# A change to a kernel

A Trainium2 kernel in raw Bass. Each change is traced through the code before it is run; then its result is given, and at the end why.

## The inputs

From the reference program:

~~~python
D_MODEL = 1024
BATCH = 1
SEQ = 1024
DEPTH = 2
DEC_BATCH = 1
DEC_SEQ = 32
PAST_LEN = 512
CHUNK = 64
Q_BLOCK = 128
D_HEAD = 64
H_A = (D_MODEL // 2) // D_HEAD
B_WIDTH = D_MODEL // 2
G_B = 4
B_CHUNK = 128
H_C = (D_MODEL // 2) // D_HEAD
KV_C = max(1, H_C // 4)
H_IDX = 4
D_IDX = 64
TOPK_MAX = 256
D_D = D_MODEL // 2
CONV_W = 3
D_FF = 4 * D_MODEL
N_EVEN = (DEPTH + 1) // 2
N_ODD = DEPTH // 2
EPS = 1e-6
NEG = -1e30
EVEN_SPLITS = (H_A * D_HEAD, H_A * D_HEAD, H_A * D_HEAD, B_WIDTH, B_WIDTH)
ODD_SPLITS = (H_C * D_HEAD, KV_C * D_HEAD, KV_C * D_HEAD, H_IDX * D_IDX, D_IDX, H_IDX, D_D, D_D, D_D)
EVEN_IN = sum(EVEN_SPLITS)
ODD_IN = sum(ODD_SPLITS)
MIX_OUT = H_A * D_HEAD + B_WIDTH
kernel_name = 'hybrid_streaming_encoder_step'
_drawn_inputs = setup_inputs
def setup_inputs(seed: int = 0) -> dict:
    key = jax.random.key(seed)
    ks = iter(jax.random.split(key, 32))
    def nrm(shape, scale=1.0):
        return jax.random.normal(next(ks), shape, jnp.float32) * scale
    def gain(shape):
        return 1.0 + 0.05 * nrm(shape)
    return {
        'x_prompt': nrm((BATCH, SEQ, D_MODEL)),
        'x_sample': nrm((DEC_BATCH, DEC_SEQ, D_MODEL)),
        'cache_a_k': nrm((N_EVEN, DEC_BATCH, PAST_LEN, H_A, D_HEAD)),
        'cache_a_v': nrm((N_EVEN, DEC_BATCH, PAST_LEN, H_A, D_HEAD)),
        'cache_c_k': nrm((N_ODD, DEC_BATCH, PAST_LEN, KV_C, D_HEAD)),
        'cache_c_v': nrm((N_ODD, DEC_BATCH, PAST_LEN, KV_C, D_HEAD)),
        'cache_c_kidx': nrm((N_ODD, DEC_BATCH, PAST_LEN, D_IDX)),
        'state_d_conv': nrm((N_ODD, DEC_BATCH, CONV_W - 1, D_D)),
        'norm_mix_g': gain((DEPTH, D_MODEL)),
        'norm_ffn_g': gain((DEPTH, D_MODEL)),
        'w_in_even': nrm((N_EVEN, D_MODEL, EVEN_IN), D_MODEL ** -0.5),
        'gq_a': gain((N_EVEN, D_HEAD)),
        'gk_a': gain((N_EVEN, D_HEAD)),
        'g_b': gain((N_EVEN, B_WIDTH)),
        'ws_b': nrm((N_EVEN, G_B, B_CHUNK, B_CHUNK), B_CHUNK ** -0.5),
        'bs_b': gain((N_EVEN, G_B, B_CHUNK)),
        'w_out_even': nrm((N_EVEN, MIX_OUT, D_MODEL), MIX_OUT ** -0.5),
        'w_in_odd': nrm((N_ODD, D_MODEL, ODD_IN), D_MODEL ** -0.5),
        'gq_c': gain((N_ODD, D_HEAD)),
        'gk_c': gain((N_ODD, D_HEAD)),
        'conv_w_d': nrm((N_ODD, CONV_W, D_D), CONV_W ** -0.5),
        'w_out_odd': nrm((N_ODD, MIX_OUT, D_MODEL), MIX_OUT ** -0.5),
        'w_ffn1': nrm((DEPTH, D_MODEL, D_FF), D_MODEL ** -0.5),
        'w_ffn2': nrm((DEPTH, D_FF, D_MODEL), D_FF ** -0.5),
    }
def setup_inputs(seed=0):
    import zlib
    import numpy as np
    out = dict(_drawn_inputs(seed))
    spreads = {}
    factors = {'gq_a': 4.208, 'gq_c': 8.0}
    for name, (base, spread) in spreads.items():
        noise = np.random.default_rng([zlib.crc32(name.encode()), seed]).standard_normal(out[name].shape)
        drawn = base * np.exp(spread * noise) if base else spread * noise
        out[name] = __import__('jax').numpy.asarray(drawn.astype(out[name].dtype))
    for name, factor in factors.items():
        out[name] = (out[name] * factor).astype(out[name].dtype)
    return out
~~~

## The kernel

This version passes the check below. Parts that the changes do not touch are left out, as marked.

~~~python
from contextlib import ExitStack
import concourse.bass as bass
from concourse import mybir
F32 = mybir.dt.float32
F32R = mybir.dt.float32r
BF16 = mybir.dt.bfloat16
I32 = mybir.dt.int32
ALU = mybir.AluOpType
ACT = mybir.ActivationFunctionType
P = 128
D = 1024
KT = D // P
TP, TS = 1024, 32
NT = TP + TS
NTT = 9
NCH, CH = 3, NT // 3
FF = 4096
PAST = 512
PT = PAST // P
HD = 64
NH = 8
EPS = 1e-6
NEG = -1e30
SC_UP = 2.0 ** 24
BIG = 2.0 ** 100
QC = 512
UN = 2048
EQ, EK, EV, EU, EVB = 0, 4, 8, 12, 16
OQ, OK, OV, OKI, OB, OC, OH = 0, 4, 5, 8, 9, 13, 17
NZ = 21
ODD_UNITS = [(896, 196), (768, 128), (0, 256), (256, 256), (512, 256),
             (1604, 256), (1860, 256), (2116, 256), (2372, 256), (1092, 256), (1348, 256)]
U_EIN, U_EOUT, U_F0, U_OIN, U_OOUT, U_F1 = 0, 10, 14, 46, 57, 61
J_N0 = 0
J_EIN = 1
E_UNITS = [0, 2, 4, 7, 9, 11, 13, 16, 22, 25]
E_COLS = [2048, 2304, 1536, 1792, 0, 256, 512, 768, 1024, 1280]
E_SVB, E_SQ, E_RQ, E_SK, E_RK = 6, 15, 18, 24, 27
J_EOUT = J_EIN + 31
J_F0 = J_EOUT + 8
J_OI = J_F0 + 160
J_OIN = J_OI + 3
J_OS = J_OIN + 10
J_OR = J_OIN + 15
J_OOUT = J_OIN + 24
J_F1 = J_OOUT + 8
NCHUNK = FF // 256
TOPK = 256
TOPK_S = (PAST + TS) // 4
SCORE0 = [0, 0, 0] + [sum(P * (b + 1) for b in range(2, n)) for n in range(3, 9)]
SC_S = sum(P * (b + 1) for b in range(2, 8))
def tok(i):
    return i * P, (P if i < 8 else TS)
def build_encoder(nc, dram):
    ctx = ExitStack()
    with ctx:
        base = (nc.sbuf_base + 31) // 32 * 32
        def at(name, offset, shape, dtype=F32):
            return nc.alloc_sbuf_tensor_at(name, shape, dtype, offset=base + offset)
        def sem(name):
            return ctx.enter_context(nc.semaphore(name))
        ZB = NT * 4
        o_z = 0
        o_h = o_z + NZ * ZB
        o_w = o_h + 2 * KT * ZB
        o_e = o_w + 6 * UN * 4
        o_f = o_e + (SC_S + PAST + TS) * 4
        Z = at("Z", o_z, [P, NZ, NT])
        xT = at("xT", o_z, [P, KT, NT])
        hid = at("hid", o_h + 4 * ZB, [P, 2, 2, 2, NT], F32R)
        rbuf = at("rbuf", o_h + 12 * ZB, [P, 2, NT])
        hz = at("hz", o_z + KT * ZB, [P, 6, 2, NT], F32R)
        sqt = at("sqt", o_z + 20 * ZB, [P, NT])
        h = at("h", o_h, [P, KT, 2, NT], F32R)
        stage = at("stage", o_w, [P, 2, UN])
        w_sp = at("w_sp", o_w + 2 * UN * 4, [P, 2, 2, UN], F32R)
# ... lines 77 to 88 left out
        G_MIX, G_FFN, G_QA, G_KA, G_VB, G_QC, G_KC, G_CW = 0, 16, 32, 33, 34, 38, 39, 40
# ... lines 90 to 110 left out
        PS = ctx.enter_context(nc.psum_tensor("PS", [P, 8, 512], F32))
        def psz(j):
            s = 3 * (j % 2)
            return PS[:, s:s + 3, 0:CH]
        def tri3(a):
            return a.rearrange("p (c n) -> p c n", c=NCH)
        spill = nc.dram_tensor("x_spill", [P, KT * NT], F32).ap()
        w_stage = [sem("w_stage0"), sem("w_stage1")]
        w_hi_done = sem("w_hi_done")
        w_split = sem("w_split")
        job_done = sem("job_done")
        set_free = [sem("set_free0"), sem("set_free1")]
# ... lines 123 to 150 left out
            def __init__(self, eng, s):
                self.eng, self.s, self.n, self.loop = eng, s, 0, 0
            def link(self, ins):
                self.mark(ins)
                self.sync()
            def mark(self, ins):
                self.n += 1
                ins.then_inc(self.s, 1)
            def sync(self):
                self.eng.wait_ge(self.s, self.n + self.loop)
            def begin(self, i, per):
                self.loop, self.first, self.per = i * per, self.n, per
            def end(self, times):
                assert self.n == self.first + self.per
                self.n, self.loop = self.first + self.per * times, 0
        def evacuated(eng, j, dj2=0):
            eng.wait_ge(set_free[j % 2], j // 2 + 1 + dj2)
        def out_start(eng, dst, src, **kw):
            eng.dma_start(dst, src, **kw).then_inc(out_dma, 16)
            outs[0] += 1
        def tile_ready(eng, blk, k):
            eng.wait_ge(h_ready, 8 * blk + k + 1)
        def gemm_tile(pe, j, slot, nk, wcol, wstep, m, rhs, dj2=0, blk=None, between=None, at_k=5, ks=range(KT)):
            if j >= 2:
                pe.wait_ge(set_free[j % 2], j // 2 + dj2)
            out = psz(j)
            for i, k in enumerate(ks[:nk]):
                if between is not None and i == at_k:
                    between()
                if blk is not None:
                    tile_ready(pe, blk, i)
                for n, (a, b) in enumerate(((0, 0), (0, 1), (1, 0))):
                    lhs = w_sp[:, slot, a, k * wstep + wcol:k * wstep + wcol + m]
                    for c in range(NCH):
                        mm = pe.matmul(out[0:m, c, :], lhs, rhs(k, b)[:, c * CH:(c + 1) * CH],
                                       start=(i == 0 and n == 0), stop=(i == nk - 1 and n == 2))
            mm.then_inc(job_done, 1)
        def ffn_h(k, b):
            return hz[:, k, b, :] if k < 6 else h[:, k - 6, b, :]
        def gemm_in_unit(pe, u, j, widths=(P, P), du=0, dj2=0, blk=None, rhs=lambda k, b: h[:, k, b, :]):
            pe.wait_ge(w_split, u + 1 + du)
            for t, m in enumerate(widths):
                gemm_tile(pe, j + t, u % 2, KT, t * P, 256, m, rhs, dj2,
                          blk if t == 0 else None)
        def pe_ffn(pe, u0, j0, blkh, c0, times):
            pe.wait_ge(w_split, u0 + 1)
            gemm_tile(pe, j0, u0 % 2, KT, 0, 256, P, ffn_h, blk=blkh)
            pe.wait_ge(ss_add, 7 * times)
            for b in range(2):
# ... lines 200 to 202 left out
            pe.matmul(PS[:, 6, 0:TS], ones[:, :], rstd[:, TP:NT], start=True, stop=True).then_inc(ss_done, 1)
            gemm_tile(pe, j0 + 1, u0 % 2, KT, P, 256, P, ffn_h)
            def chunk(c, first_up=True, du=0, dj2=0, dh=0):
                u, j = u0 + 2 * c + 1, j0 + 2 + 10 * c
                if first_up:
                    gemm_in_unit(pe, u, j, du=du, dj2=dj2, rhs=ffn_h)
                    u, j = u + 1, j + 2
                pe.wait_ge(w_split, u + 1 + du)
                pe.wait_ge(hid_ready, c0 + 2 * c + 2 + dh)
                for m in range(KT):
                    gemm_tile(pe, j + m, u % 2, 2, m * P, D, P, lambda k, b: hid[:, c % 2, k, b, :], dj2)
            with pe.Fori(0, 7) as i:
                for c in range(2):
# ... lines 216 to 223 left out
            def up(c, dj2=0, dt=0):
                j = j0 if c == 0 else j0 + 2 + 10 * (c - 1)
                for t in range(2):
                    n = c0 + 2 * c + t
                    evacuated(act, j + t, dj2)
                    x = rbuf[:, t, :]
                    act.activation(x, x, ACT.Square).then_inc(s_done, 1)
                    act.wait_ge(s_done, n + 1 + dt)
                    act.activation(hid[:, c % 2, t, 0, :], x, ACT.Copy).then_inc(hhi_done, 1)
# ... lines 233 to 237 left out
        def dve_ffn(dve, ch, j0, c0, times, last=True):
            dve.wait_ge(rt_done, 3 * times)
            ch.link(dve.reciprocal(rstd[:, :], rstd[:, :]))
            def low(c, t, dt=0):
                dve.wait_ge(hhi_done, c0 + 2 * c + t + 1 + dt)
                dve.tensor_tensor(hid[:, c % 2, t, 1, :], rbuf[:, t, :], hid[:, c % 2, t, 0, :].bitcast(F32),
                                  ALU.subtract).then_inc(hid_ready, 1)
            def up(c, dj2=0, dj=0, dt=0, last=True):
                j = j0 if c == 0 else j0 + 2 + 10 * (c - 1)
                for t in range(2):
                    dve.wait_ge(job_done, j + t + 1 + dj)
                    dve.scalar_tensor_tensor(tri3(rbuf[:, t, :]), psz(j + t), 0.0, tri3(rstd[:, :]), ALU.max,
                                             ALU.mult).then_inc(set_free[(j + t) % 2], 1)
                    if t == 0 or last:
                        low(c, t, dt)
            def down(c, dj2=0, dj=0, dt=0, low_of=None):
                j = j0 + 2 + 10 * c + (2 if c < 15 else 0)
                for m in range(KT):
                    dve.wait_ge(job_done, j + m + 1 + dj)
                    dve.tensor_tensor(tri3(xT[:, m, :]), psz(j + m), tri3(xT[:, m, :]),
                                      ALU.add).then_inc(set_free[(j + m) % 2], 1)
                    if m == 0 and low_of is not None:
                        low(low_of, 1, dt)
# ... lines 261 to 269 left out
        def x_tile_ready(eng, n, m):
            if n == 0:
                eng.wait_ge(xT_ready, NTT)
            else:
                evacuated(eng, {1: J_EOUT, 2: J_F0 + 152, 3: J_OOUT, 4: J_F1 + 152}[n] + m)
        NBLK = [0, 2, 3, 5]
        GAIN = [G_MIX, G_FFN, G_MIX + 8, G_FFN + 8]
        def act_pre_ffn(act, n):
            for k in range(KT):
                x_tile_ready(act, n, k)
                if k == 0:
# ... lines 281 to 289 left out
        def dve_pre_ffn(dve, n, j0):
            dve.wait_ge(x_back, 16 * (n // 2 + 1))
            for k in range(KT):
                dve.wait_ge(job_done, j0 + k + 1)
                dve.tensor_tensor(tri3(xT[:, k, :]), psz(j0 + k), tri3(xT[:, k, :]),
# ... lines 295 to 307 left out
        def act_x_sums(act):
# ... lines 309 to 316 left out
            act.wait_ge(vmix, 16)
            for k in range(KT):
                act.activation(h[:, k, 0, :], xT[:, k, :], ACT.Copy, scale=gv[:, G_MIX + k:G_MIX + k + 1]).then_inc(hi_done, 1)
                if k == 3:
# ... lines 321 to 325 left out
        def dve_x_lo(dve, ch):
            for k in range(KT):
                dve.wait_ge(hi_done, k + 1)
                dve.scalar_tensor_tensor(h[:, k, 1, :], xT[:, k, :], gv[:, G_MIX + k:G_MIX + k + 1],
                                         h[:, k, 0, :].bitcast(F32), ALU.mult, ALU.subtract).then_inc(h_ready, 1)
                if k == 4:
                    dve_x_diag(dve, ch)
        def dve_x_diag(dve, ch):
            dve.wait_ge(xss_done, NTT + 1)
            ch.link(dve.reciprocal(xss[:, 0, :], xss[:, 1, :]))
            for i in range(NTT):
                dve.tensor_scalar(diag[:, i, :], ident[:, :], xss[:, 0, i:i + 1], None, ALU.mult).then_inc(xd_done, 1)
        def pe_x_spread(pe):
            pe.wait_ge(xd_done, NTT)
            d = diag[:, :, :].rearrange("p i n -> p (i n)")
            for c in range(NCH):
                mm = pe.matmul(psz(J_N0)[:, c, :], ones[:, :], d[:, c * CH:(c + 1) * CH], start=True, stop=True)
            mm.then_inc(job_done, 1)
# ... lines 344 to 346 left out
        def act_n2(act):
            def high(k):
                act.activation(h[:, k, 0, :], xT[:, k, :], ACT.Copy, scale=gv[:, G_MIX + 8 + k:G_MIX + 9 + k]).then_inc(hi_done, 1)
            for k in range(KT):
                if k == 7:
                    act.wait_ge(job_done, J_F0 + 160)
# ... lines 353 to 367 left out
            def add(m):
                j = J_F0 + 152 + m
                dve.wait_ge(job_done, j + 1)
                dve.tensor_tensor(tri3(xT[:, m, :]), psz(j), tri3(xT[:, m, :]), ALU.add).then_inc(set_free[j % 2], 1)
            def low(k):
                dve.wait_ge(hi_done, 25 + N2_KS.index(k))
                dve.scalar_tensor_tensor(h[:, k, 1, :], xT[:, k, :], gv[:, G_MIX + 8 + k:G_MIX + 9 + k],
                                         h[:, k, 0, :].bitcast(F32), ALU.mult, ALU.subtract).then_inc(h_ready, 1)
            def square(k):
                dve.wait_ge(sq_done, 8 + k + 1)
                if k >= 2:
                    dve.wait_ge(n2_sq, k - 1)
                dve.tensor_tensor(rstd[:, :], Z[:, N2_SQ, :] if k == 1 else rstd[:, :], Z[:, N2_SQ + k, :],
                                  ALU.add).then_inc(n2_sq, 1)
# ... lines 382 to 402 left out
        def pe_n2_spread(pe):
            pe.wait_ge(n2_sq, 7)
            for b in range(2):
                pe.matmul(PS[:, 6 + b, :], ones[:, :], rstd[:, 512 * b:512 * b + 512], start=True,
                          stop=True).then_inc(n2_sum, 1)
        def pe_n2_tail(pe):
            pe.wait_ge(n2_root, 1)
            pe.matmul(PS[:, 6, 0:TS], ones[:, :], rstd[:, TP:NT], start=True, stop=True).then_inc(n2_sum, 1)
        def act_mix(act, b, slots, done, count, stored, bytes_):
            act.wait_ge(done, count)
            act.wait_ge(stored, bytes_)
            if b == 4:
                act.wait_ge(y_done, 28)
            for k, s in enumerate(slots):
                act.activation(h[:, k, 0, :], Z[:, s, :], ACT.Copy).then_inc(hi_done, 1)
            act.wait_ge(h_ready, 8 * b + 8)
            act.dma_start(xT[:, :, :].rearrange("p k n -> p (k n)"), spill).then_inc(x_back, 16)
        def dve_mix(dve, b, slots):
            for k, s in enumerate(slots):
                dve.wait_ge(hi_done, 8 * b + k + 1)
                dve.tensor_tensor(h[:, k, 1, :], Z[:, s, :], h[:, k, 0, :].bitcast(F32),
                                  ALU.subtract).then_inc(h_ready, 1)
        def pe_outproj(pe, u0, j0, b):
            for s in range(4):
                gemm_in_unit(pe, u0 + s, j0 + 2 * s, blk=b if s == 0 else None)
# ... lines 428 to 431 left out
        def act_squares(act, s0, sq0, cnt):
            for t in range(cnt):
                act.activation(Z[:, sq0 + t, :], Z[:, s0 + t, :], ACT.Square).then_inc(zsq, 1)
        def act_root(act, r, j, cnt):
            act.wait_ge(job_done, j + 1)
            act.activation(tri3(r[0:32 * cnt, :]), psz(j)[0:32 * cnt], ACT.Sqrt,
                           bias=eps[0:32 * cnt, 0:1]).then_inc(set_free[j % 2], 1)
        def pe_sums(pe, tiles, j, q0):
            pe.wait_ge(set_free[j % 2], j // 2)
            for t, x in enumerate(tiles):
                pe.wait_ge(zsq, q0 + t + 1)
                for c in range(NCH):
                    mm = pe.matmul(psz(j)[32 * t:32 * t + 32, c, :], heads[:, :], x[:, c * CH:(c + 1) * CH],
                                   start=True, stop=True)
            mm.then_inc(job_done, 1)
        def dve_spread4(dve, ch, x):
            ch.link(dve.memset(x[:, :, :], 0.0))
            for t in range(4):
                r = slice(32 * t, 32 * t + 32)
                ins = dve.tensor_copy(x[r, t, :], spread[r, :])
                if t < 3:
                    ch.link(ins)
            ins.then_inc(sp4, 1)
        def pe_spread4(pe, x, r, j, group):
            pe.wait_ge(sp4, max(1, group))
            pe.wait_ge(zr, group + 1)
            for t in range(4):
                pe.wait_ge(set_free[(j + t) % 2], (j + t) // 2)
                for c in range(NCH):
                    mm = pe.matmul(psz(j + t)[:, c, :], x[:, t, :], r[:, c * CH:(c + 1) * CH], start=True, stop=True)
                mm.then_inc(job_done, 1)
        def dve_recip(dve, r, j, cnt):
            evacuated(dve, j)
            dve.reciprocal(r[0:32 * cnt, :], r[0:32 * cnt, :]).then_inc(zr, 1)
        def dve_scale(dve, s0, g, j, cnt):
            for t in range(cnt):
                dve.wait_ge(job_done, j + t + 1)
                dve.scalar_tensor_tensor(tri3(Z[:, s0 + t, :]), tri3(Z[:, s0 + t, :]), gv[:, g:g + 1], psz(j + t),
                                         ALU.mult, ALU.mult).then_inc(set_free[(j + t) % 2], 1)
# ... lines 471 to 474 left out
        def pe_turn(pe, bank, s, i):
            c0, m = tok(i)
            for t in range(4):
                mm = pe.transpose(PS[0:m, bank, t * P:(t + 1) * P], Z[:, s + t, c0:c0 + m], ident[:, :])
            return mm
        def pe_vb_turns(pe, items):
            pe.wait_ge(zn, 4)
            for i in items:
                if i >= 2:
                    pe.wait_ge(vb_read, i - 1)
                pe_turn(pe, 6 + i % 2, EVB, i).then_inc(vb_turned, 1)
        def pe_v_turns(pe):
            evacuated(pe, J_EIN + 26)
            evacuated(pe, J_EIN + 25)
            for i in range(NTT):
                if i >= 2:
                    pe.wait_ge(v_read, i - 1)
                pe_turn(pe, 6 + i % 2, EV, i).then_inc(v_turned, 1)
        def act_v_turns(act):
            for i in range(NTT):
                _, m = tok(i)
                act.wait_ge(v_turned, i + 1)
                act.activation(vtok[0:m, i, :], PS[0:m, 6 + i % 2, :], ACT.Copy).then_inc(v_read, 1)
        def pe_k_turns(pe):
            evacuated(pe, J_EOUT - 1)
            evacuated(pe, J_EOUT - 2)
            pe.wait_ge(v_read, NTT)
            for n in range(NTT):
                if n >= 8:
                    pe.wait_ge(turn_rd[n % 2], (n - 8) // 2 + 1)
                pe_turn(pe, n % 8, EK, n).then_inc(turned, 1)
        def read_k_turns(eng, par):
            for n in range(par, NTT, 2):
                _, m = tok(n)
                eng.wait_ge(turned, n + 1)
                if par == 0:
                    ins = eng.tensor_copy(ktok[:, n, :] if n < 8 else kts[0:m, :], PS[0:m, n % 8, :])
                else:
                    ins = eng.activation(ktok[0:m, n, :], PS[0:m, n, :], ACT.Copy)
                ins.then_inc(turn_rd[par], 1)
# ... lines 515 to 520 left out
        def pe_ws(pe):
            pe.wait_ge(ws_in, 32)
            pe.wait_ge(vb_read, NTT)
            for g in range(4):
                mm = pe.transpose(PS[:, 6, g * P:(g + 1) * P], wsb[:, g, :], ident[:, :])
            mm.then_inc(ws_t, 1)
            pe.matmul(PS[:, 7, :], ones[0:1, :], bsr[:, :], start=True, stop=True).then_inc(ws_t, 1)
        def pe_spatial(pe, items):
            pe.wait_ge(ws_rd, 3)
            for i in items:
                c0, m = tok(i)
                if i >= 2:
                    pe.wait_ge(sg_rd, 2 * i - 3)
                out = PS[:, 6 + i % 2, :].rearrange("p (g q) -> p g q", g=4)
                for g in range(4):
                    mm = pe.matmul(out[:, g, 0:m], vb_tile(i, m)[:, g * P:(g + 1) * P], wsT[0:m, g, 0:m],
                                   start=True, stop=True)
                mm.then_inc(sg_done, 1)
        def dve_vb_read(dve, items):
            for i in items:
                _, m = tok(i)
                dve.wait_ge(vb_turned, i + 1)
                dve.tensor_copy(vb_tile(i, m), PS[0:m, 6 + i % 2, :]).then_inc(vb_read, 1)
        def dve_ws(dve):
            dve.wait_ge(ws_t, 1)
            dve.tensor_copy(wsT[:, :, :], PS[:, 6, :].rearrange("p (g q) -> p g q", g=4)).then_inc(ws_rd, 1)
            dve.wait_ge(ws_t, 2)
            dve.tensor_copy(wsb[:, :, :], PS[:, 7, :].rearrange("p (g q) -> p g q", g=4)).then_inc(ws_rd, 1)
            dve.wait_ge(ws_rd, 2)
            dve.memset(wsT[64:128, :, 0:64], 0.0).then_inc(ws_rd, 1)
# ... lines 551 to 563 left out
        def pe_even_proj(pe):
            def unit(n, *between):
                pe.wait_ge(w_split, U_EIN + n + 1)
                for t in range(2):
                    gemm_tile(pe, J_EIN + E_UNITS[n] + t, n % 2, KT, t * P, 256, P, lambda k, b: h[:, k, b, :],
                              blk=0 if n == t == 0 else None, between=(lambda: pe_x_spread(pe)) if n == t == 0 else None)
                    if between:
                        between[t]()
# ... lines 572 to 594 left out
            def gelu(n0, s):
                for t in range(2):
                    evacuated(act, J_EIN + n0 + t)
                    act.activation(Z[:, s + t, :], Z[:, s + t, :], ACT.Gelu_apprx_tanh).then_inc(g_done, 1)
# ... lines 599 to 620 left out
            def out(j, s):
                j += J_EIN
                dve.wait_ge(job_done, j + 1)
                dve.tensor_tensor(tri3(Z[:, s, :]), psz(j), tri3(rstd[:, :]), ALU.mult)\
                   .then_inc(set_free[j % 2], 1)
# ... lines 626 to 659 left out
        STEPS = [(0, [0, 1, 2, 3], 0, P), (1, [0, 1], 0, 2 * P), (1, [2, 3], 0, 2 * P)]
        STEPS += [(b_, [p_], 0, (b_ + 1) * P) for b_ in (2, 3) for p_ in range(4)]
        ONE = len(STEPS)
# ... lines 663 to 666 left out
        NS = len(STEPS)
        ORDER = [0, 1, 2, 3, 8, 4, 5, 6, 7]
# ... lines 669 to 672 left out
        def zps(s):
            return PS[:, 2 * (s % 2):2 * (s % 2) + 2, :]
        def newest(s):
            return s < ONE or (s - ONE) % 2 == 0
        def columns(s):
            b, ps, k0, w = STEPS[s]
            return w if b == 8 else len(ps) * w
        def kept_at(s):
            n = columns(s)
            if s < ONE:
                return kept[s % 2], (QC if s // 2 % 2 == 0 else 2 * QC + 2) - n
            end = 2 * QC + 2 - (0 if newest(s) else columns(s - 1))
            return kept[(ONE + (s - ONE) // 2) % 2], end - n
        def kept_free(s):
            x, c0 = kept_at(s)
            for t in range(s - 1 if newest(s) else s - 2, -1, -1):
                y, d0 = kept_at(t)
                if y is x and d0 < c0 + columns(s) and c0 <= d0 + columns(t):
                    return t + 1
            return 0
        SCANS = [sum(2 * columns(x) // STEPS[x][3] for x in range(s + 1)) for s in range(NS)]
# ... lines 694 to 718 left out
        def pe_z(pe, s):
# ... lines 720 to 726 left out
            if newest(s):
                for e in range(2):
                    for n in range(len(ps)):
                        mm = pe.matmul(z[:, e, (n + 1) * w - P:(n + 1) * w], dneg_r[:, :], ident_r[:, :],
                                       start=False, stop=True, skip_group_check=True)
# ... lines 732 to 751 left out
        def pe_w_turns(pe, s, e):
            n = columns(s)
            pe.wait_ge(a_w, s + 1)
            if s >= 1:
                pe.wait_ge(a_pt[e], s)
            for c in range(0, n, P):
                m = min(P, n - c)
                mm = pe.transpose(PS[0:m, 4 + e, c:c + P], sg[s % 5][:, e, c:c + m], ident[:, :])
            mm.then_inc(a_tn[e], 1)
# ... lines 761 to 783 left out
        def w_out(eng, s, e):
            m, n = (TS, P) if columns(s) < P else (P, columns(s))
            eng.wait_ge(a_tn[e], s + 1)
            if s >= 2:
                eng.wait_ge(a_pv, s - 1)
            return wT[e][0:m, s % 2, 0:n], PS[0:m, 4 + e, 0:n]
# ... lines 790 to 817 left out
                        dve.wait_ge(a_sc, SCANS[it - 1])
                    for e in range(2):
                        dve.wait_ge(a_st, 2 * it + e + 1)
                        for c in range(0, columns(it), w):
                            at_e = x[:, e, c0 + c:c0 + c + w]
                            dve.tensor_tensor_scan(at_e[:, ::-1], zps(it)[:, e, c:c + w][:, ::-1],
                                                   ones[:, 0:1].to_broadcast([P, w]),
                                                   1.0 if newest(it) else x[:, e, c0 + w:c0 + w + 1],
                                                   ALU.mult, ALU.mult).then_inc(a_sc, 1)
        def act_stick(act):
            for t in (1, 3):
                act.wait_ge(b_kt, t + 1)
                act.activation(kpT[:, t, :], PS[:, 4 + t, :], ACT.Copy).then_inc(b_kr[1], 1)
            for it in range(NS + 3):
                if it < NS:
                    n = columns(it)
                    z = zps(it)[:, :, 0:n]
                    act.wait_ge(a_z, it + 1)
                    if it >= 5:
                        act.wait_ge(a_tn[1], it - 4)
                    act.activation(sg[it % 5][:, :, 0:n], z, ACT.Sigmoid).then_inc(a_sg, 1)
                    act.wait_ge(a_sg, it + 1)
                    for e in range(2):
                        act.activation(z[:, e, :], z[:, e, :], ACT.Sigmoid, scale=-1.0).then_inc(a_st, 1)
                if 0 <= it - 3 < NS:
                    dst, src = w_out(act, it - 3, 0)
                    act.activation(dst, src, ACT.Copy).then_inc(a_pt[0], 1)
        def pool_stick(pool):
            for s in range(NS):
                n = columns(s)
                x, c0 = kept_at(s)
                w = sg[s % 5][:, :, 0:n]
                pool.wait_ge(a_sc, SCANS[s])
                pool.tensor_tensor(w, w, x[:, :, c0 + 1:c0 + 1 + n], ALU.mult).then_inc(a_w, 1)
        r2 = lambda name, off, shape, dt=F32: at(name, o_h + off, shape, dt)
        Lb = r2("Lb", 0, [P, 6, D])
        vtc = r2("vtc", 24576, [P, NTT, P])
        ktc = r2("ktc", 29184, [P, NTT, P])
        kpTc = r2("kpTc", 33792, [P, 2, PAST])
        vptc = r2("vptc", 37888, [P, PT, P])
        m01 = r2("m01", 44032, [P, 2, 256])
        sel = Z[:, 6:9, 0:D]
        cinp = r2("cinp", 46080, [P, 4, NT + 4])
        st = r2("st", 63040, [P, 4, 72])
        yc = at("yc", o_z + OC * ZB, [P, NT + 2])
        ytap = at("ytap", o_z + (OC + 2) * ZB, [P, NT + 2])
        zslot = lambda name, s, shape: at(name, o_z + s * ZB, shape)
        qi = zslot("qi", 15, [P, 2, NT])
        kiD = zslot("kiD", 13, [P, NT])
        kipt = zslot("kipt", 14, [P, PT, P])
        kipT = at("kipT", o_z + 14 * ZB + 2112, [P, PAST])
        kitok = zslot("kitok", 17, [P, NTT, HD])
        reach = at("reach", o_z + 6 * ZB, [P, SC_S + PAST + TS], BF16)
        pT = [at(f"pT{i}", o, [P, D]) for i, o in enumerate((o_z + 6 * ZB, o_z + 6 * ZB + 4096,
                                                             o_z + OH * ZB, o_z + OH * ZB + 4096))]
        kS = Z[:, 8, :]
        kip_in, kid_in, kid_cp = sem("kip_in"), sem("kid_in"), sem("kid_cp")
        i_tp, i_rd = sem("i_tp"), sem("i_rd")
        ki_out, out_c = sem("ki_out"), sem("out_c")
        kptc = zslot("kptc", 7, [P, 2, PT, P])
        sel_done = sem("sel_done")
        spread5 = zslot("spread5", 9, [P, 5, P])
        O_SQ = [17, 18, 19, 20, 9]
        r_o = Z[:, 10, :]
        OT = [0, 1, 2, 3, 4, 5, 13, 14, 15, 16, 17, 18, 19, 20, 9, 10, 11, 12]
        OJ = [J_OIN + j for j in (0, 1, 2, 3, 4, 5, 6, 7, 8, 9, 11, 12, 13, 14, 20, 21, 22, 23)]
        cand_set, act_count = sem("cand_set"), sem("act_count")
        c_tp, c_rd = sem("c_tp"), [sem("c_rd_dve"), sem("c_rd_act")]
        ks_in, cp_in, vp_in, cst_in = sem("ks_in"), sem("cp_in"), sem("vp_in"), sem("cst_in")
        cv_done, y_done = sem("cv_done"), sem("y_done")
        cv_tp, cv_rd, out_s = sem("cv_tp"), sem("cv_rd"), sem("out_s")
        c_l, c_m, c_e, c_t, c_pv = (sem(x) for x in ("c_logits", "c_max", "c_exp", "c_turned", "c_pv"))
        c_pt = [sem("c_pt_act"), sem("c_pt_dve")]
        c_r, c_n, c_at = sem("c_recip"), sem("c_norm"), sem("c_at")
        NPAIR = 36
        BLOCKS = [0, 1, 2, 3, 8, 4, 5, 6, 7]
        ROWS = [P] * 6 + [TS]
        SC0 = [SCORE0[b] for b in range(2, 8)] + [SC_S]
        SCN = [P * (b + 1) for b in range(2, 8)] + [PAST + TS]
        ACT_BLOCKS, DVE_BLOCKS = (5, 4, 3), (2, 1, 6, 0)
        def banks(b, n, m):
            return PS[0:m, b:b + 2, :].rearrange("p b n -> p (b n)")[:, 0:n]
        def act_z_evac(act, j0, s0, n, func):
            Zf = Z[:, :, :].rearrange("p s n -> p (s n)")
            with act.Fori(0, n // 2) as i:
                for t in range(2):
                    act.wait_ge(job_done, j0 + t + 1 + i * 2)
                    dst = Zf[:, bass.ds(i * (2 * NT) + (s0 + t) * NT, NT)]
                    act.activation(tri3(dst), psz(j0 + t), func).then_inc(set_free[(j0 + t) % 2], 1)
        def pe_odd_sums(pe):
            pe.wait_ge(set_free[J_OS % 2], J_OS // 2)
            pe.wait_ge(n2_done, 3)
            for c in range(NCH):
                pe.matmul(psz(J_OS)[:, c, :], ones[0:1, :], Z[0:1, s_epsv, c * CH:(c + 1) * CH], start=True, stop=False)
            for t in range(5):
                pe.wait_ge(zsq, 13 + t)
                g = 32 * (t % 4)
                for c in range(NCH):
                    mm = pe.matmul(psz(J_OS)[g:g + 32, c, :], (heads5 if t == 4 else heads)[:, :],
                                   Z[:, O_SQ[t], c * CH:(c + 1) * CH], start=False, stop=(t > 0))
            mm.then_inc(job_done, 1)
        def pe_odd_spread(pe):
            pe.wait_ge(sp4, 2)
            pe.wait_ge(zr, 3)
            for t in range(5):
                j = J_OR + t
                pe.wait_ge(set_free[j % 2], j // 2)
                for c in range(NCH):
                    mm = pe.matmul(psz(j)[:, c, :], spread5[:, t, :], r_o[:, c * CH:(c + 1) * CH], start=True, stop=True)
                mm.then_inc(job_done, 1)
        UNITS = [(bi, t, c, min(512, SCN[bi] - c)) for bi in range(7) for t in range(2) for c in range(0, SCN[bi], 512)]
        GEMM_AT = [1, 4, 7, 10, 13, 16, 19, 21, 23]
        s_mm, s_relu, s_acc = sem("s_logits"), sem("s_relu"), sem("s_acc")
        oi_mm, oi_rd = sem("oi_chunk"), sem("oi_chunk_read")
        def s_banks(n, m, w):
            b0 = 2 * (n % 3)
            return PS[0:m, b0:b0 + 2, 0:w]
        def pe_scores(pe):
            pe.wait_ge(w_split, U_OIN + 3)
            for n, (bi, t, c, w) in enumerate(UNITS):
                if n >= 3:
                    pe.wait_ge(s_acc, 2 * n - 4)
                m = ROWS[bi]
                for e in range(2):
                    r = slice(64 * e, 64 * e + 64)
                    q = qi[r, t, (bi + 2) * P:(bi + 3) * P] if bi < 6 else qi[r, t, TP:NT]
                    if bi < 6:
                        keys = kiD[r, c:c + w]
                    else:
                        keys = kipT[r, :] if c == 0 else kiD[r, TP:NT]
                    mm = pe.matmul(s_banks(n, m, w)[:, e, :], q, keys, start=True, stop=True)
                mm.then_inc(s_mm, 1)
                if n in GEMM_AT:
                    pe_oi_part(pe, GEMM_AT.index(n))
        def pe_oi_part(pe, g):
            c, part = g // 3, g % 3
            if c == 2 and part == 0:
                pe.wait_ge(oi_rd, 1)
            terms = [(k, n, a, b) for k in range(KT) for n, (a, b) in enumerate(((0, 0), (0, 1), (1, 0)))]
            for k, n, a, b in terms[8 * part:8 * part + 8]:
                mm = pe.matmul(PS[:, 6 + c % 2, 0:CH], w_sp[:, U_OIN % 2, a, k * 256:k * 256 + P],
                               h[:, k, b, c * CH:(c + 1) * CH], start=(k == n == 0), stop=(k == KT - 1 and n == 2))
            if part == 2:
                mm.then_inc(oi_mm if c < 2 else job_done, 1)
        def pe_odd(pe):
            hh = lambda k, b: h[:, k, b, :]
            pe.wait_ge(w_split, U_OIN + 1)
            gemm_tile(pe, J_OI, U_OIN % 2, KT, P, 256, 68, hh, blk=3, ks=N2_KS)
            pe_n2_spread(pe)
            gemm_tile(pe, J_OI + 1, U_OIN % 2, KT, 0, 256, P, hh, between=lambda: pe_n2_tail(pe), at_k=2)
            evacuated(pe, J_OI)
            for i in range(NTT):
                c0, m = tok(i)
                mm = pe.transpose(PS[0:m, 7 - i // 7, (i % 7) * 68:(i % 7 + 1) * 68], Z[0:68, OKI, c0:c0 + m],
                                  ident[0:68, 0:68])
            mm.then_inc(i_tp, 1)
            def kip_turns():
                pe.wait_ge(kip_in, 32)
                pe.wait_ge(i_rd, 6)
                for i in range(PT):
                    mm = pe.transpose(PS[:, 6, i * P:(i + 1) * P], kipt[:, i, :], ident[:, :])
                mm.then_inc(i_tp, 1)
            pe.wait_ge(w_split, U_OIN + 2)
            gemm_tile(pe, J_OI + 2, (U_OIN + 1) % 2, KT, 0, 256, P, hh, between=kip_turns)
            evacuated(pe, J_OI + 1)
            evacuated(pe, J_OI + 2)
            pe.wait_ge(kid_in, 16)
            pe.wait_ge(kid_cp, 1)
            pe.wait_ge(i_rd, 7)
            pe_scores(pe)
            pe.wait_ge(s_acc, 2 * len(UNITS))
            gemm_tile(pe, J_OIN + 1, U_OIN % 2, KT, P, 256, P, hh)
            for s in range(1, 5):
                gemm_in_unit(pe, U_OIN + 2 + s, J_OIN + 2 * s)
            pe_odd_sums(pe)
            gemm_in_unit(pe, U_OIN + 7, J_OIN + 11)
            gemm_in_unit(pe, U_OIN + 8, J_OIN + 13)
            pe_odd_spread(pe)
            gemm_in_unit(pe, U_OIN + 9, J_OIN + 20)
            gemm_in_unit(pe, U_OIN + 10, J_OIN + 22)
            evacuated(pe, J_OOUT - 1)
            evacuated(pe, J_OOUT - 2)
            for n in range(6):
                s, b0 = (OV, 4) if n < 3 else (OK, -3)
                for t in range(3):
                    i = (n % 3) * 3 + t
                    c0, m = tok(i)
                    mm = pe.transpose(PS[0:m, b0 + n, t * P:(t + 1) * P], Z[:, s, c0:c0 + m], ident[:, :])
                if n == 2:
                    pe.wait_ge(cst_in, 16)
                    for j in range(2):
                        mm = pe.transpose(PS[:, 6, 3 * P + 4 * j:3 * P + 4 * j + 4], crow[0:4, j, :], ident[0:4, 0:4])
                mm.then_inc(c_tp, 1)
            pe.wait_ge(cp_in, 64)
            for n in range(2):
                for i in range(PT):
                    mm = pe.transpose(PS[:, 7 - 4 * n, i * P:(i + 1) * P], kptc[:, n, i, :], ident[:, :])
                mm.then_inc(c_tp, 1)
            pe.wait_ge(c_rd[0], 5)
            pe.wait_ge(c_rd[1], 6)
            pe.wait_ge(ks_in, 32)
            for it in range(NPAIR + 3):
                if it == 8:
                    pe.wait_ge(cv_done, 6)
                    for n, c in enumerate((NT + 2, TP)):
                        for j in range(2):
                            mm = pe.transpose(PS[0:4, 1, (2 * n + j) * P:(2 * n + j + 1) * P], cinp[:, :, c + j], ident[:, :])
                        mm.then_inc(cv_tp, 1)
                if it < NPAIR:
                    b, p = BLOCKS[it // 4], it % 4
                    g = p // 2
                    c0, m = tok(b)
                    if it >= 1:
                        pe.wait_ge(c_m, 2 * it)
                    if b < 8:
                        for c in range(0, (b + 1) * P, 512):
                            w = min(512, (b + 1) * P - c)
                            for e in range(2):
                                keys = Z[:, OK, :] if g == e else kS
                                r = slice(64 * e, 64 * e + 64)
                                mm = pe.matmul(PS[:, 2 * e + c // 512, 0:w], Z[r, OQ + p, c0:c0 + P], keys[r, c:c + w],
                                               start=True, stop=True)
                                if c + w == (b + 1) * P:
                                    mm.then_inc(c_l, 1)
                    else:
                        for e in range(2):
                            r = slice(64 * e, 64 * e + 64)
                            pe.matmul(PS[0:TS, 2 * e, :], Z[r, OQ + p, TP:NT], kpTc[r, 0 if g == e else 1, :],
                                      start=True, stop=True)
                        for e in range(2):
                            keys = Z[:, OK, :] if g == e else kS
                            r = slice(64 * e, 64 * e + 64)
                            pe.matmul(PS[0:TS, 2 * e + 1, 0:TS], Z[r, OQ + p, TP:NT], keys[r, TP:NT],
                                      start=True, stop=True).then_inc(c_l, 1)
                if 0 <= it - 2 < NPAIR:
                    pe_p_turns(pe, 2 * (it - 2))
                if 0 <= it - 3 < NPAIR:
                    pe_pv(pe, it - 3)
                if 0 <= it - 2 < NPAIR:
                    pe_p_turns(pe, 2 * (it - 2) + 1)
            pe.wait_ge(c_at, 9)
            pe_outproj(pe, U_OOUT, J_OOUT, 4)
        def pe_p_turns(pe, t):
            b, e = BLOCKS[t // 8], t % 2
            pe.wait_ge(c_n, t + 1)
            if t >= 1:
                pe.wait_ge(c_pt[1 - e], (t - 1) // 2 + 1)
            if b < 8:
                for kt in range(b + 1):
                    mm = pe.transpose(PS[:, 4 + kt // 4, (kt % 4) * P:(kt % 4 + 1) * P],
                                      Lb[:, t % 6, kt * P:(kt + 1) * P], ident[:, :])
            else:
                for kt in range(5):
                    w = P if kt < 4 else TS
                    mm = pe.transpose(PS[0:w, 4, kt * TS:(kt + 1) * TS],
                                      Lb[0:TS, t % 6, kt * P:kt * P + w], ident[0:TS, 0:TS])
            mm.then_inc(c_t, 1)
        def pe_pv(pe, i):
            q, b, p = i // 4, BLOCKS[i // 4], i % 4
            g = p // 2
            for e in range(2):
                pe.wait_ge(c_pt[e], i + 1)
            if p == 0 and q >= 2:
                pe.wait_ge(c_at, q - 1)
            if p == 0 and b == 8:
                pe.wait_ge(vp_in, 16)
            n, m = (b + 1, P) if b < 8 else (5, TS)
            for kt in range(n):
                for e in range(2):
                    w = pT[(2 * i + e) % 4]
                    if b < 8:
                        w, v = w[:, kt * P:(kt + 1) * P], vtc[:, kt, g * HD:(g + 1) * HD]
                    elif kt < 4:
                        w, v = w[:, kt * TS:(kt + 1) * TS], vptc[:, kt, g * HD:(g + 1) * HD]
                    else:
                        w, v = w[0:TS, kt * TS:(kt + 1) * TS], vtc[0:TS, 8, g * HD:(g + 1) * HD]
                    mm = pe.matmul(PS[64 * e:64 * e + 64, 6 + q % 2, p * P:p * P + m], v, w,
                                   start=(kt == 0), stop=(kt == n - 1))
            mm.then_inc(c_pv, 1)
        def act_odd(act, ch):
            evacuated(act, J_OI)
            act.activation(kiD[0:64, :], Z[0:64, OKI, :], ACT.Copy).then_inc(kid_cp, 1)
            def oi_chunk(c):
                dst = Z[:, OT[0], c * CH:(c + 1) * CH]
                if c < 2:
                    act.wait_ge(oi_mm, c + 1)
                    act.activation(dst, PS[:, 6 + c, 0:CH], ACT.Copy).then_inc(oi_rd, 1)
                else:
                    act.wait_ge(job_done, J_OIN + 1)
                    act.activation(dst, PS[:, 6, 0:CH], ACT.Copy).then_inc(set_free[J_OIN % 2], 1)
            for n, (bi, t, c, w) in enumerate(UNITS):
                act.wait_ge(s_mm, n + 1)
                x = s_banks(n, ROWS[bi], w)
# ... lines 1111 to 1113 left out
            oi_chunk(2)
            act.wait_ge(s_acc, 2 * len(UNITS))
            act.wait_ge(ki_out, 32)
            def count(n):
                act.wait_ge(cand_set, n + 1)
                for bi in ACT_BLOCKS:
                    r = slice(SC0[bi], SC0[bi] + SCN[bi])
                    act.activation(reach[:, r], score[:, r], ACT.Sign, scale=-1.0, bias=bs_[:, n % 2, bi:bi + 1],
                                   accum_out=bs_[:, 2, bi:bi + 1]).then_inc(act_count, 1)
# ... lines 1123 to 1166 left out
        def pt_out(eng, t):
            b, e = BLOCKS[t // 8], t % 2
            x = pT[t % 4]
            eng.wait_ge(c_t, t + 1)
            if t >= 4:
                eng.wait_ge(c_pv, t // 2 - 1)
            pieces = ((x[:, 0:(b + 1) * P], banks(4, (b + 1) * P, P)),) if b < 8 else \
                     ((x[0:TS, P:P + TS], PS[0:TS, 4, P:P + TS]), (x[:, 0:P], PS[:, 4, 0:P]))
            for dst, src in pieces:
                ins = eng.activation(dst, src, ACT.Copy) if e == 0 else eng.tensor_copy(dst, src)
            ins.then_inc(c_pt[e], 1)
        def dve_odd(dve, ch):
            def out(j, dst, r, m=P):
                dve.wait_ge(job_done, j + 1)
                dve.tensor_tensor(tri3(dst), psz(j)[0:m], tri3(Z[0:m, r, :]), ALU.mult).then_inc(set_free[j % 2], 1)
# ... lines 1182 to 1193 left out
            dve.wait_ge(i_rd, 7)
            for n, (bi, t, c, w) in enumerate(UNITS):
                m = ROWS[bi]
                tile = bi + 2 if bi < 6 else 8
                s = score[0:m, SC0[bi] + c:SC0[bi] + c + w]
                dve.wait_ge(s_relu, n + 1)
                for e in range(2):
                    x, hh = s_banks(n, m, w)[:, e, :], 2 * t + e
                    v = wi[0:m, tile, hh:hh + 1]
                    if hh == 0:
                        dve.tensor_scalar(s, x, v, None, ALU.mult).then_inc(s_acc, 1)
                    else:
                        dve.wait_ge(s_acc, 2 * n + e)
                        dve.scalar_tensor_tensor(s, x, v, s, ALU.mult, ALU.add).then_inc(s_acc, 1)
                if t == 1 and c + w == SCN[bi] and bi < 6:
                    dve.wait_ge(s_acc, 2 * n + 2)
                    ch.link(dve.memset(score[0:64, SC0[bi] + SCN[bi] - 64:SC0[bi] + SCN[bi]], NEG))
            CNT, KV, KEPT, THR, UP, LOW = range(2, 8)
# ... lines 1212 to 1215 left out
            up_ = lambda r: state[:, r, 0:7].bitcast(I32)
            dve.wait_ge(s_acc, 2 * len(UNITS))
            dve.wait_ge(oi_rd, 2)
            ch.mark(dve.memset(f(CNT), 0.0))
# ... lines 1220 to 1291 left out
            LE = CNT
# ... lines 1293 to 1409 left out
        def sp_odd(sp_, weights):
            w = cols(dram["w_in_odd"][0])
            def unit(n):
                c, width = ODD_UNITS[n]
                weights(U_OIN + n, w[:, :, c:c + width], width)
            unit(0)
            unit(1)
# ... lines 1417 to 1462 left out
        rows = lambda w: w.rearrange("(r p) n -> p r n", p=P)
        stage_in = [stage[:, s, :].rearrange("p (k n) -> p k n", k=KT) for s in range(2)]
        stage_dn = [stage[:, s, :].rearrange("p (k n) -> p k n", k=2) for s in range(2)]
        CONSTS = 3
        @block.sync
        def _(sp_):
# ... lines 1469 to 1484 left out
            def weights(u, src, width=256, du=0):
                s = u % 2
                if u >= 2:
                    sp_.wait_ge(w_split, u - 1 + du)
                dst = stage_in[s][:, :, 0:width] if src.shape[1] == KT else stage_dn[s]
                sp_.dma_start(dst, src).then_inc(w_stage[s], 16)
            def gate_weights():
                sp_.dma_start(wsb[:, :, :], dram["ws_b"][0].rearrange("g p q -> p g q")).then_inc(ws_in, 16)
                sp_.dma_start(bsr[:, :], dram["bs_b"].rearrange("a g p -> a (g p)")).then_inc(ws_in, 16)
            def ffn_units(u0, w1, w2):
                weights(u0, w1[:, :, 0:256])
                with sp_.Fori(0, NCHUNK - 1) as c:
                    weights(u0 + 1, w1[:, :, bass.ds(c * 256 + 256, 256)], du=c * 2)
                    weights(u0 + 2, w2[:, bass.ds(c * 2, 2), :], du=c * 2)
                weights(u0 + 31, w2[:, 30:32, :])
# ... lines 1500 to 1535 left out
        def _(pool):
# ... lines 1537 to 1545 left out
            def last_job(u):
                if u < U_EOUT:
                    return J_EIN + E_UNITS[u] + 1
                for u0, j0, n in ((U_EOUT, J_EOUT, 4), (U_OOUT, J_OOUT, 4)):
                    if u0 <= u < u0 + n:
                        return j0 + 2 * (u - u0) + 1
                if U_OIN <= u < U_OOUT:
                    n = u - U_OIN
                    return J_OI + 2 * n + (1 if n in (0, 7, 8) else 6 if n > 8 else 0)
                u0, j0 = (U_F0, J_F0) if u < U_OIN else (U_F1, J_F1)
                n = u - u0
                if n == 0:
# ... lines 1558 to 1561 left out
            def split(u, du=0, ds=0, dj=0):
# ... lines 1563 to 1569 left out
                for q in range(0, UN, 512):
                    pool.wait_ge(w_hi_done, 4 * u + q // 512 + 1 + 4 * du)
                    lo = pool.tensor_tensor(w_sp[:, s, 1, q:q + 512], stage[:, s, q:q + 512],
                                            w_sp[:, s, 0, q:q + 512].bitcast(F32), ALU.subtract)
                lo.then_inc(w_split, 1)
            def split_ffn(u0):
                for n in range(3):
                    split(u0 + n)
                with pool.Fori(0, NCHUNK - 2) as i:
                    for n in (3, 4):
                        split(u0 + n, du=i * 2, ds=i * 16, dj=i * 10)
                split(u0 + 31)
# ... lines 1582 to 1588 left out
            split_ffn(U_F0)
            split(U_OIN)
            pool.wait_ge(n2_sq, 7)
            split(U_OIN + 1)
            for u in range(U_OIN + 2, U_OOUT + 1):
                split(u)
            pool_odd(pool)
# ... lines 1596 to 1662 left out
        def _(pe):
            pe.wait_ge(consts, CONSTS)
            for i in range(NTT):
                c0, m = tok(i)
                pe.wait_ge(x_in[i], 16)
                if i >= 4:
                    pe.wait_ge(xT_ready, i - 3)
                for k in range(KT):
                    mm = pe.transpose(PS[:, 2 * (i % 4) + k // 4, (k % 4) * P:(k % 4) * P + m],
                                      xtok[0:m, i, k * P:(k + 1) * P], ident[0:m, 0:m])
# ... lines 1673 to 1682 left out
            pe_ffn(pe, U_F1, J_F1, 5, 32, 2)
            for m in range(KT):
                x_tile_ready(pe, 4, m)
            for i in range(NTT):
                c0, m = tok(i)
                if i >= 4:
                    pe.wait_ge(y_rd[i % 2], (i - 4) // 2 + 1)
                for k in range(KT):
                    mm = pe.transpose(PS[0:m, 2 * (i % 4) + k // 4, (k % 4) * P:(k % 4 + 1) * P],
                                      xT[:, k, c0:c0 + m], ident[:, :])
                mm.then_inc(y_tp, 1)
_INS = ["x_prompt", "x_sample", "cache_a_k", "cache_a_v", "cache_c_k", "cache_c_v", "cache_c_kidx", "state_d_conv",
        "norm_mix_g", "norm_ffn_g", "w_in_even", "gq_a", "gk_a", "g_b", "ws_b", "bs_b", "w_out_even",
        "w_in_odd", "gq_c", "gk_c", "conv_w_d", "w_out_odd", "w_ffn1", "w_ffn2"]
_OUTS = [("y_prompt", (1, TP, D)), ("y_sample", (1, TS, D)),
# ... lines 1698 to 1705 left out
def kernel(**inputs):
# ... lines 1707 to 1712 left out
    for name in _INS:
        a = _np.ascontiguousarray(inputs[name])
        arrays[f"in_{name}"] = a
        dram[name] = nc.dram_tensor(f"in_{name}", a.shape, _mybir.dt.from_np(a.dtype), kind="ExternalInput").ap()
    for name, shape in _OUTS:
        dram[name] = nc.dram_tensor(f"out_{name}", shape, _mybir.dt.float32, kind="ExternalOutput").ap()
# ... lines 1719 to 1722 left out
~~~

## The check

Each version is built for the chip and then run in the instruction-level simulator with its race detector on. The run must end, and the outputs must be finite and agree with the reference within bounds. A version can fail by a data race, a semaphore race, a deadlock, NaN or inf, wrong values, a read of memory that it has not written, or a refusal by the build. The simulator fills memory that was never written with NaN and refuses most reads of bytes that still belong to an earlier tile. The race detector takes semaphore waits and drains, with what follows from them, as order. Queue order serves between TensorE's matmuls and transposes, except in the row-tile case below; on another engine it does not order a compute instruction's write after an earlier compute instruction's read, whatever the distance. It also counts as data races, when nothing orders them, two engines on one PSUM bank and 32-partition quadrant, reads included; two matmuls from different row tiles of one tiling mode into one bank and quadrant; and two Pool instructions in which different Q7 cores both read or both write the same 16 partitions, the cores being counted from each operand's start partition. A wait on an engine's compute instruction covers its earlier compute instructions. Most reads of SBUF or PSUM bytes last written under another tensor's name are refused, padding included.

## Change 1, to the kernel above

~~~diff
--- before.py
+++ after.py
@@ -933,7 +933,6 @@
             b0 = 2 * (n % 3)
             return PS[0:m, b0:b0 + 2, 0:w]
         def pe_scores(pe):
-            pe.wait_ge(w_split, U_OIN + 3)
             for n, (bi, t, c, w) in enumerate(UNITS):
                 if n >= 3:
                     pe.wait_ge(s_acc, 2 * n - 4)
@@ -950,6 +949,8 @@
                 if n in GEMM_AT:
                     pe_oi_part(pe, GEMM_AT.index(n))
         def pe_oi_part(pe, g):
+            if g == 0:
+                pe.wait_ge(w_split, U_OIN + 3)
             c, part = g // 3, g % 3
             if c == 2 and part == 0:
                 pe.wait_ge(oi_rd, 1)
@@ -985,8 +986,9 @@
             pe.wait_ge(kid_cp, 1)
             pe.wait_ge(i_rd, 7)
             pe_scores(pe)
+            pe.wait_ge(s_acc, 2 * len(UNITS) - 2)
+            gemm_tile(pe, J_OIN + 1, U_OIN % 2, KT, P, 256, P, hh)
             pe.wait_ge(s_acc, 2 * len(UNITS))
-            gemm_tile(pe, J_OIN + 1, U_OIN % 2, KT, P, 256, P, hh)
             for s in range(1, 5):
                 gemm_in_unit(pe, U_OIN + 2 + s, J_OIN + 2 * s)
             pe_odd_sums(pe)
~~~

### Trace

1. Hunks, in order.
   - Hunk 1 removes `pe.wait_ge(w_split, U_OIN + 3)` from the head of `pe_scores`.
   - Hunk 2 puts the same wait in `pe_oi_part`, under `if g == 0`.
   - Hunk 3 puts `pe.wait_ge(s_acc, 2 * len(UNITS) - 2)` before the gemm of job `J_OIN + 1`, and keeps the full `s_acc` wait after it. It touches PSUM banks of `psz(J_OIN + 1)`, the score banks, and `w_sp` slot `U_OIN % 2`.

2. Constants. `SCN` is 384, 512, 640, 768, 896, 1024, 544, so `UNITS` has 2+2+4+4+4+4+4 = 24 entries, n = 0..23. `J_EIN` = 1, `J_EOUT` = 32, `J_F0` = 40, `J_OI` = 200, `J_OIN` = 203. `U_OIN` = 46. The partial wait is for 46, the full one for 48.

3. Hunks 1 and 2: do units 0 and 1 read anything the old wait protected? Their matmuls read `qi[r, t, ...]` and `kiD[r, c:c + w]`, not `w_sp`. Before `pe_scores` the PE still does `evacuated(pe, J_OI + 1)`, `evacuated(pe, J_OI + 2)`, and waits on `kid_in`, `kid_cp` and `i_rd` 7. Jobs 201 (banks 3-5) and 202 (banks 0-2) are therefore evacuated before unit 0 writes banks 0,1 and unit 1 banks 2,3.

4. Did the old wait also carry an order from Pool? `w_split` 48 was already waited for (`pe.wait_ge(w_split, U_OIN + 2)`), so only the split of unit 48 lay in between. Its printed operands are in `stage` and in slot 0 of `w_sp`; the two tensors together fill exactly `6 * UN * 4` bytes from `o_w`; the region at `o_e` begins after them, and Z lies before. Lines inside `split` are partly left out, but the printed operands share nothing with scores.

5. First reader of unit 48's weights. `GEMM_AT` = [1, 4, ..., 23], so after unit 1 `pe_oi_part(pe, 0)` runs, and its first act is now the wait for `w_split` 49. Middle trip, n = 10: g = 3, c = 1, part 0, bank 7, later in the same queue. Last, n = 23: g = 8, c = 2, part 2, bank 6, incrementing `job_done` to 204. Every reader of slot 0 follows the wait, the gemm in hunk 3 included.

6. Can the later wait deadlock? `last_job(46)` has n = 0 and gives `J_OI + 1` = 201, a job finished before scores begin. Nothing the split prints waiting for depends on scores 0 or 1, so moving a wait later adds no cycle.

7. Hunk 3, banks. Job 204 is even: `psz` gives banks 0, 1, 2. Score units use banks `2 * (n % 3)` and the next: unit 21 has 0,1; unit 22 has 2,3; unit 23 has 4,5. Is bank 2 of unit 22 read out at 46? DVE gives two `s_acc` increments per unit, so 44 ends unit 21, 45 and 46 end unit 22. DVE alone increments it in the printed code, and each e = 1 step waits for e = 0. DVE reads unit 22 only after `dve.wait_ge(s_relu, n + 1)` = 23, so ACT's pass on that unit is behind too.

8. What still runs during the gemm? ACT and DVE work on unit 23 in banks 4,5, and `oi_chunk(2)` reads bank 6. The Trainium skill's PSUM page makes collision a matter of the same bank and quadrant; {0,1,2} against {4,5,6} share none.

9. Row tiles. Scores use 64-row slices, one bank per e. Their writes to banks 0-2 are complete, since DVE consumed them before 46. The gemm's full-array writes therefore meet no in-flight row tile there.

10. Other gemm conditions. `set_free[0]` must reach 102, which `evacuated(pe, J_OI + 2)` (202 // 2 + 1 = 102) already had. `job_done` stays in order: 204 from the last part, 205 from the gemm. The following job, 205, has banks 3-5, where unit 23 lives; the retained wait for 48 stands before that loop, and inside it `gemm_tile` waits for `set_free[1]` before the job's matmuls.

11. Does an early `job_done` 205 release someone too soon? `last_job(48)` = 204 lets Pool refill slot 0 only after the gemm. ACT waits for `s_acc` at 48 after `oi_chunk(2)` before later printed work, and DVE has its own accumulations ahead. The DMAs in `sp_odd` are left out and are not guessed at. PE's score reads of `qi` and `kiD` precede the gemm in PE's in-order matmuls anyway.

12. No fault emerged. The riskiest new access is the gemm's write of bank 2 while unit 23 is still accumulating; `pe.wait_ge(s_acc, 2 * len(UNITS) - 2)` closes it, since 46 ends unit 22 and unit 23 sits in banks 4,5. Arithmetic is unchanged, so the forecast is a pass.

Verdict before the run: it passes the check (chance of passing: 94 in 100).

### Result

The version passed the check. It also gave the right result on a Trainium2 chip.

## Why change 1 passed

A near version failed with a data race:

~~~text
PsumBankConflict: PSUM bank conflict (core 0): PE WRITE(PS) and the earlier DVE READ(PS) both use PSUM bank 0, partitions 0-31, and nothing orders them: the earlier instruction is DVE instruction #589 and engine PE is only synchronized with DVE instructions through #588.
[cut]
~~~

From that version to this one:

~~~diff
--- before.py
+++ after.py
@@ -931,5 +931,5 @@
         oi_mm, oi_rd = sem("oi_chunk"), sem("oi_chunk_read")
         def s_banks(n, m, w):
-            b0 = 4 - 2 * (n % 3)
+            b0 = 2 * (n % 3)
             return PS[0:m, b0:b0 + 2, 0:w]
         def pe_scores(pe):
~~~

The place most easily broken is the gemm of job `J_OIN + 1` = 204. It now starts at `s_acc` 46, while DVE may still be reading unit 23. Job 204 is even, so `psz` gives banks 0, 1, 2.

With `b0 = 2 * (n % 3)`, unit 21 sits in banks 0,1, unit 22 in 2,3 and unit 23 in 4,5. Count 46 is the second accumulation of unit 22, so banks 0-3 are read out, and unit 23 shares no bank with the gemm.

The near version has `b0 = 4 - 2 * (n % 3)`, which puts unit 23 in banks 0,1. Its message says a PE write and an earlier DVE read of bank 0, partitions 0-31, are unordered, PE being synchronized only through DVE #588. Likely #588 is unit 22's last accumulation and #589 unit 23's first: `ROWS[6]` is `TS` = 32 rows, and no memset follows for `bi` = 6.

The deciding rule, that two engines on one bank and quadrant need an order, is stated by the message and by the Trainium skill's PSUM page. The retained `pe.wait_ge(s_acc, 2 * len(UNITS))` guards job 205 in banks 3-5. The moved `w_split` wait still precedes the first read of unit 48's weights.

The trace in hindsight. Steps 7 and 8 decided it: the wait for 46 ends units 21 and 22, and banks {0,1,2} stay apart from unit 23's {4,5}. Recounting gives 24 units, job 204 in banks 0-2, and 102 for `set_free[0]`, as written.

Step 7's remark on ACT's pass leans on `s_relu` increments in left-out lines of `act_odd`. Step 4 leans on partly left-out lines of `split`, and step 11 leaves the DMAs of `sp_odd` open. The pass settles those three doubts for the simulator, and the stated chip result shows correct values there.

To carry over. When a wait before a matmul job is weakened to a count short of the last reader, compute which PSUM banks the still-unread units occupy and compare them with the banks of that job; the rotation formula for the banks decides the case as much as the count does.
